# A change to a kernel

A Trainium2 kernel in raw Bass. Each change is traced through the code before it is run; then its result is given, and at the end why.

## The inputs

From the reference program:

~~~python
D_MODEL = 1024
BATCH = 1
SEQ = 512
DEPTH = 1
SB_HEADS = 8
SB_HEAD_DIM = 64
SB_WIDTH = SB_HEADS * SB_HEAD_DIM
MLA_HEADS = 8
MLA_NOPE_DIM = 64
MLA_ROPE_DIM = 32
MLA_V_DIM = 64
MLA_Q_RANK = 384
MLA_KV_RANK = 256
MLA_WIDTH = MLA_HEADS * MLA_V_DIM
MLA_QK_DIM = MLA_NOPE_DIM + MLA_ROPE_DIM
Q_BLOCK = 128
ROPE_BASE = 10000.0
EPS = 1e-6
SPLITS = (SB_WIDTH, SB_WIDTH, SB_WIDTH, SB_WIDTH,
          MLA_Q_RANK, MLA_KV_RANK, MLA_ROPE_DIM, MLA_WIDTH,
          D_MODEL, D_MODEL)
IN_WIDTH = int(sum(SPLITS))
SPLIT_POINTS = tuple(int(v) for v in np.cumsum(SPLITS)[:-1])
PLE_DIM = 256
MIX_WIDTH = D_MODEL
GDN_WIDTH = D_MODEL // 2
GDN_HEAD_DIM = 128
GDN_HEADS = GDN_WIDTH // GDN_HEAD_DIM
FOX_WIDTH = MIX_WIDTH - GDN_WIDTH
FOX_HEAD_DIM = 64
FOX_HEADS = FOX_WIDTH // FOX_HEAD_DIM
CONV_WIDTH = 4
CHUNK = 64
D_FF = -(-8 * D_MODEL // (3 * 256)) * 256
IN_SIZES = [3 * GDN_WIDTH, GDN_WIDTH, GDN_HEADS, GDN_HEADS, 3 * FOX_WIDTH, FOX_HEADS]
def setup_inputs(seed=0):
    out = dict(first_inputs(seed))
    for name, value in second_inputs(seed + 1).items():
        if name != "x":
            out[name + "_2"] = value
    return out
def setup_inputs(seed=0):
    import zlib
    import numpy as np
    out = dict(_drawn_inputs(seed))
    spreads = {}
    factors = {'b_ada': 7.882,
     'norm_gain': 8.0,
     'q_norm_gain': 8.0,
     'w_uq': 5.191,
     'kv_norm_gain': 8.0,
     'ple_norm_w_2': 3.625}
    for name, (base, spread) in spreads.items():
        noise = np.random.default_rng([zlib.crc32(name.encode()), seed]).standard_normal(out[name].shape)
        drawn = base * np.exp(spread * noise) if base else spread * noise
        out[name] = __import__('jax').numpy.asarray(drawn.astype(out[name].dtype))
    for name, factor in factors.items():
        out[name] = (out[name] * factor).astype(out[name].dtype)
    return out
~~~

## The kernel

This version passes the check below. Parts that the changes do not touch are left out, as marked.

~~~python
import math
from contextlib import ExitStack
import concourse.bass as bass
import numpy as np
from concourse import mybir
F32 = mybir.dt.float32
F32R = mybir.dt.float32r
I32 = mybir.dt.int32
BF16 = mybir.dt.bfloat16
ALU = mybir.AluOpType
ACT = mybir.ActivationFunctionType
AX = mybir.AxisListType
S = 512
D = 1024
NB = D // 128
# ... lines 16 to 20 left out
O_IDENT, O_NIDENT, O_ONES, O_NONES, O_TRI, O_COL = 0, 128, 256, 384, 512, 640
NCST = 648
R_MC, R_MS, R_MG = (128 * i for i in range(3))
NRC = 384
G_LM, G_LT = 0, 640
NGC = 768
V_NG, V_BA, V_AN, V_FN, V_PN, V_LN = 0, 8, 32, 40, 48, 56
V_QN, V_KN, V_GN, V_CV = 64, 67, 69, 70
# ... lines 29 to 36 stand in the diff
                ("kr", 0, 8, 96) if i == 5 else ("sz", i - 6, 8, 128), ("ada", 16 + i, 8, 128)]
    out += [("sz", i, 8, 128) for i in (2, 3)] + [("mz", i, 8, 128) for i in range(4)]
# ... lines 39 to 50 left out
    for m in range(NB):
# ... lines 52 to 54 left out
class Sig:
    def __init__(self, sem, keys, step=1):
        self.sem = sem
        self.at = {k: (n + 1) * step for n, k in enumerate(keys)}
    def __call__(self, key=0):
        return self.sem, self.at[key]
class Steps:
    def __init__(self, sem):
        self.sem, self.n = sem, 0
# ... lines 64 to 69 left out
    def wait_ge(self, sem, value):
        if self.met.get(id(sem), 0) < value:
            self.met[id(sem)] = value
            self.eng.wait_ge(sem, value)
NRAW, NHL, LOOK = 3, 4, 2
PIECES = {"pp": (4, 4), "uq": (3, 3, 2), "uk": (4,), "uv": (4,), "wa": (2,) * 4, "wb": (2,) * 4}
# ... lines 76 to 80 left out
KB_ORDER = (0, 1, 3, 2)
QB, QO = [1, 2, 1, 0], [384, 0, 0, 0]
# ... lines 83 to 88 stand in the diff
def delta_banks():
    order = []
# ... lines 91 to 137 left out
def build(nc, w_all, cst_d, rc_d, gc_d, rm_d, vec_d, x_d, c_d, pos_d, ada_d, p_d, out_d):
    PLAN = chunks()
    OFF, at = [], 0
# ... lines 141 to 149 left out
    with top:
        def sem(n):
            return top.enter_context(nc.semaphore(n))
        def sig(n, keys=(0,), step=1):
            return Sig(sem(n), keys, step)
        def sb(stack, name, shape, dt=F32):
            return stack.enter_context(nc.sbuf_tensor(name, shape, dt))
        PB = [top.enter_context(nc.psum_tensor(f"pb{i}", [128, 512], F32)) for i in range(8)]
        cst = sb(top, "cst", [128, NCST])
        vec = sb(top, "vec", [128, NVEC])
        xT = sb(top, "xT", [128, NB, S])
# ... lines 161 to 167 left out
        rsb = sb(top, "rsb", [128, S])
        tmpf = sb(top, "tmpf", [128, 2, S])
        mod = sb(top, "mod", [128, 24])
        sc8 = sb(top, "sc8", [128, 16])
        epsc = sb(top, "epsc", [128, 5])
        with ExitStack() as tmp:
            rcf = sb(tmp, "rcf", [128, NRC])
        ple = nc.dram_tensor("ple_scratch", (D, S), F32, kind="Internal").ap()
        one = ExitStack()
        zs = sb(one, "zs", [128, 8, S])
        cosk, sink = (sb(one, n, [128, S]) for n in ("cosk", "sink"))
        krs = sb(one, "krs", [96, S])
        gbt = sb(one, "gbt", [128, NB, S])
        hhi = sb(one, "hhi", [128, NB, S], F32R)
        hlo = sb(one, "hlo", [128, NB, S], F32R)
        gst = ExitStack()
# ... lines 184 to 193 stand in the diff
            rk = sb(pre, "rk", [128, S])
        with ExitStack() as s1:
            qp = sb(s1, "qp", [128, 8, S])
            kp = sb(s1, "kp", [128, 4, S])
            sbv = sb(s1, "sbv", [128, 4, S])
# ... lines 199 to 221 left out
        rowt = sb(k2, "rowt", [128, S])
# ... lines 223 to 227 left out
        cols = sb(k2, "cols", [128, 3, 4, 4])
        with ExitStack() as hs:
# ... lines 230 to 232 left out
            lg = sb(hs, "lg", [96, S])
            pr_ = sb(hs, "pr_", [96, 2])
# ... lines 235 to 266 left out
        s1c = cst[0:96, O_COL + 2:O_COL + 3]
        nat = rsb[:, :].rearrange("p (a b) -> p a b", a=4)
# ... lines 269 to 272 left out
        def cb(o):
            return cst[:, o:o + 128]
        def fr(ap):
            return ap.bitcast(F32)
        def vc(i, p0=0, p1=128):
            return vec[p0:p1, i:i + 1]
        def hh(x, h, t_):
            return x[:, h, 128 * t_:128 * t_ + 128]
        def bc4(i, h):
            return cols[:, i, :, h:h + 1].to_broadcast([128, 4, 128])
        def v3(x):
            return x.rearrange("p (a b) -> p a b", a=4)
        def c3_(o, src=None):
            src = cst if src is None else src
# ... lines 287 to 292 stand in the diff
            w = WN[i]
            hi, lo = (x[:, w % NHL, 0:kb * n].rearrange("p (k n) -> p k n", k=kb) for x in (whi, wlo))
            return hi, lo, w
# ... lines 296 to 298 left out
        CST, VEC, RCF, PIN, CIN, POS, GC, RM = (
            sig(n, step=16) for n in ("d_cst", "d_vec", "d_rcf", "d_p", "d_c", "d_pos", "d_gc", "d_rm"))
# ... lines 301 to 318 stand in the diff
                 [(r, m) for r in "wdp" for m in range(1, 7)])
        NT = sig("dve_normed", [("2", b) for b in range(8)] + [(r, b) for r in "wd" for b in range(8)])
# ... lines 321 to 327 stand in the diff
        MODS = sig("dve_mods", range(NB))
        ZPLE = sig("act_zple", range(8))
        QZERO = sig("pool_qzero", (0, 1))
        QPE, KPE, SBV = sig("act_qp", range(8)), sig("dve_kp", range(4)), sig("act_sbv", range(4))
# ... lines 332 to 350 left out
        COMB, FO = sig("dve_comb", range(4)), sig("act_fo", range(4))
        GBE, GBK, TGA = sig("dve_gbe", range(8)), sig("pe_gbk", range(4)), sig("act_tga", range(8))
# ... lines 353 to 362 stand in the diff
        L2S, L2N = sig("dve_l2s", range(8)), sig("dve_l2n", range(8))
        VZERO, YI, RG = sig("pool_vzero"), sig("pool_y", range(4)), sig("pool_rg", range(7))
        PD, AD, VD = (sig(n, keys) for n, keys in zip(("pe_delta", "act_delta", "dve_delta"), delta_order()))
# ... lines 366 to 371 stand in the diff
            return PROJ((name, idx, q))
        def used(w):
            name, idx = PLAN[WCH[w]][:2]
            return PROJ((name, idx, pieces(name, idx) - 1))
        def sync_program(e):
            S_ = Queue(e)
            loaded = [0]
            def load(upto):
                while loaded[0] < min(upto, len(PLAN)):
                    i = loaded[0]
                    if i >= NRAW:
                        name, idx = PLAN[i - NRAW][:2]
                        if name == "ada":
                            S_.wait_ge(*ADA(idx))
                        else:
                            S_.wait_ge(*WLO(WN[i - NRAW]))
                    _, _, kb, n = PLAN[i]
                    e.dma_start(raw[:, i % NRAW, 0:kb * n], w_all[OFF[i]:OFF[i] + 128 * kb * n].rearrange(
# ... lines 390 to 416 stand in the diff
                e.dma_start(plr[:, m, :], ple[128 * m + 512:128 * m + 640, :]).then_inc(PLIN[m + 4].sem, 16)
            for m in (0, 2, 3, 4, 1, 5, 6, 7):
                S_.wait_ge(*(FING(m) if m < 2 else FIN(m)))
                e.dma_start(out_d[m * 128:m * 128 + 128, :], xT[:, m, :]).then_inc(OUT.sem, 16)
            S_.wait_ge(*OUT(7))
        def pool_program(e):
            G = Queue(e)
            def rope_sum(key, dst, j):
                buf = (tmpf, sq)[j % 2]
                if j:
                    G.wait_ge(*ROPED(j - 2 if j > 1 else "kr"))
                G.wait_ge(*ROPEX(key))
                G.wait_ge(*ROPEY(key))
                e.tensor_tensor(dst, buf[64:96, 0, :], buf[64:96, 1, :], ALU.add).then_inc(ROPED.sem, 1)
            def sb_low(h):
                G.wait_ge(*QZERO(1))
                G.wait_ge(*SBHI(h))
                if h > 1:
                    G.wait_ge(*ROPED("kr"))
                if h:
# ... lines 437 to 443 stand in the diff
            G.wait_ge(*CST())
            e.tensor_scalar(ang[:, :], ang[:, :], cst[:, O_COL:O_COL + 1], None, ALU.mult).then_inc(GPS.sem, 1)
# ... lines 446 to 450 left out
            for step_ in (2048.0, 1.0):
                G.wait_ge(*GPS.tick())
                e.tensor_scalar(rn[:, :], ang[:, :], 1 / (2 * math.pi * step_), 12582912.0, ALU.mult, ALU.add
                                ).then_inc(GPS.sem, 1)
                G.wait_ge(*GPS.tick())
                e.tensor_scalar(rn[:, :], rn[:, :], 12582912.0, None, ALU.subtract).then_inc(GPS.sem, 1)
                for pt in parts:
                    G.wait_ge(*GPS.tick())
                    e.tensor_scalar(rk[:, :], rn[:, :], -step_ * pt, None, ALU.mult).then_inc(GPS.sem, 1)
                    G.wait_ge(*GPS.tick())
                    e.tensor_tensor(ang[:, :], ang[:, :], rk[:, :], ALU.add).then_inc(GPS.sem, 1)
# ... lines 462 to 469 stand in the diff
                e.memset(qp[64 - 64 * r:128 - 64 * r, :, :].rearrange("p (m r) n -> p m r n", r=2)[:, :, r, :], 0.0
                         ).then_inc(QZERO.sem, 1)
# ... lines 472 to 475 left out
            G.wait_ge(*ZA(3))
            G.wait_ge(*SBPV(3))
            for h in range(8):
                rope_sum(h, qc[64:96, h, :], h + 1)
            for m in range(8):
                G.wait_ge(*MG(m))
                e.dma_start(xT[:, m, :], x_d[m * 128:m * 128 + 128, :]).then_inc(XBACK[m].sem, 16)
            G.wait_ge(*NRM("r1"))
            G.wait_ge(*RSQ(("n12", "exp")))
# ... lines 485 to 487 left out
            G.wait_ge(*L2N(7))
            G.wait_ge(*GZ(3))
            e.memset(vn2[:, :, :], 0.0).then_inc(VZERO.sem, 1)
            G.wait_ge(*GC())
            for h in range(4):
                G.wait_ge(*VD(("nt", h)))
# ... lines 494 to 508 left out
        def tensor_program(e):
# ... lines 510 to 520 left out
            def project(name, idx, m, b, act, q=0, n0=0, k0=0, start=True, stop=True, mark=None):
                hi, lo, w = weights_of(name, idx)
                ah, al, key = act
                kn = hi.shape[1]
                T.wait_ge(*WLO(w))
                if start:
                    bank(b)
                for k in range(kn):
                    T.wait_ge(*LO(key(k0 + k)))
                    t = mm3(PB[b][0:m, :], hi[:, k, n0:n0 + m], lo[:, k, n0:n0 + m], ah[:, k0 + k, :], al[:, k0 + k, :],
                            start and k == 0, stop and k == kn - 1)
                    if mark and k < 4:
                        t.then_inc(mark.sem, 1)
                t.then_inc(PROJ.sem, 1)
            def project_group(chs, act, order=range(8), split=True):
                ah, al, key = act
                order = list(order)
                def high(name, idx, m, b, k):
                    hi, lo, w = weights_of(name, idx)
# ... lines 540 to 548 left out
                def low(name, idx, m, b, k):
                    hi, lo, w = weights_of(name, idx)
                    T.wait_ge(*LO(key(k)))
                    t = mm(PB[b][0:m, :], hi[:, k, 0:m], al[:, k, :], False, k == order[-1])
                    if k == order[-1]:
                        t.then_inc(PROJ.sem, 1)
# ... lines 555 to 564 left out
            def project_nat(name, banks, act):
                ah, al, key = act
                for c in range(4):
                    hi, lo, w = weights_of(name, c)
                    T.wait_ge(*WLO(w))
                    for q in range(2):
                        k = 2 * c + q
                        T.wait_ge(*LO(key(k)))
# ... lines 573 to 578 left out
            def sum_squares(b, key, src, more=None):
                bank(b)
                t = e.matmul(PB[b][:, :], ones, src, start=True, stop=more is None)
# ... lines 582 to 585 left out
                free[b] = [RSQ((key, "ln"))]
            def act1(k):
                return "1", k
            h1 = (hhi, hlo, act1)
            T.wait_ge(*CST())
            for b in range(NB):
# ... lines 592 to 606 stand in the diff
            def filler_a():
                for m in range(5):
                    project(*(("cq", m) if m < 3 else ("ckv", m - 3)), 128, 7, h1)
# ... lines 610 to 616 left out
                project("kr", 0, 96, 7, h1)
# ... lines 618 to 699 left out
            hi, lo, w = weights_of("uv", 0)
# ... lines 701 to 778 left out
            for m in range(8):
                b = m % 4
                project("wb", m // 2, 128, b, (hhi[:, 4:8, :], hlo[:, 4:8, :], lambda k: ("o", 4 + k)), n0=128 * (m % 2))
# ... lines 782 to 784 left out
            for m in range(8):
                b = 4 + m if m < 2 else (m - 2) % 4
                if m > 1:
                    project("wo", m, 128, b, mact)
# ... lines 789 to 792 left out
            def act2(k):
# ... lines 794 to 811 stand in the diff
            def spread(b, row, start, stop):
                sel = identR[:, row:row + 1].to_broadcast([128, 128])
                T.wait_ge(*LO(("r", 0)))
# ... lines 815 to 820 left out
            def filler_q():
                for m in range(12):
                    project("gqkv", m, 128, 7, h2)
# ... lines 824 to 1037 left out
        def scalar_program(e):
            A = Queue(e)
            split_to = [0]
            def copy(out, in_, **kw):
                return e.activation(out, in_, ACT.Copy, **kw)
            def conv(name, idx=0, look=LOOK):
                while split_to[0] < min(PIDX[name, idx] + 1 + look, len(PLAN)):
                    i = split_to[0]
                    split_to[0] += 1
                    if PLAN[i][0] == "ada":
                        continue
                    w, n = WN[i], PLAN[i][2] * PLAN[i][3]
                    A.wait_ge(*RAW(i))
                    if w >= NHL:
                        A.wait_ge(*used(w - NHL))
                    copy(whi[:, w % NHL, 0:n], raw[:, i % NRAW, 0:n]).then_inc(WHI.sem, 1)
            def root(dst, b, n, key, bias=eps_c, scale=0.0):
                A.wait_ge(*NRM(key))
# ... lines 1056 to 1061 stand in the diff
                if b > 1:
                    A.wait_ge(*XSS(b - 2))
                e.activation(sq[:, b % 2, :], xT[:, b, :], ACT.Square).then_inc(XSQ.sem, 1)
            A.wait_ge(*XSS(7))
            A.wait_ge(*EPSR())
# ... lines 1067 to 1085 stand in the diff
                if b > 1:
                    A.wait_ge(*LO(("1", b - 2)))
                e.activation(tmpf[:, b % 2, :], xT[:, b, :], ACT.Identity, scale=sc8[:, b:b + 1], bias=mod[:, b:b + 1]
# ... lines 1089 to 1094 stand in the diff
            e.activation(rn[:, :], ang[:, :], ACT.Abs).then_inc(ACS.sem, 1)
# ... lines 1096 to 1113 stand in the diff
            def filler_a():
                for m in range(5):
                    conv(*(("cq", m) if m < 3 else ("ckv", m - 3)))
                    if m == 3:
                        yield
                        A.wait_ge(*XR(7))
                        root(rsb[:, :], 6, 384, "cq")
# ... lines 1121 to 1123 left out
                    e.activation((ssq[:, :], sq[:, 1, :], sq[:, 0, :], ssq[:, :], sq[:, 0, :])[m], gbt[:, m, :], ACT.Square
# ... lines 1125 to 1205 left out
            def softmax_exp(f, h):
# ... lines 1207 to 1211 left out
                for qi in QI_ORDER:
                    d = P[:, PO[qi]:PO[qi] + QN[qi]]
                    src = PB[QB[qi]][:, QO[qi]:QO[qi] + QN[qi]] if f == "m" else d
# ... lines 1215 to 1266 left out
            for m in range(8):
# ... lines 1268 to 1271 left out
                copy(mhi[:, m, :], gbt[:, m, :]).then_inc(HI.sem, 1)
# ... lines 1273 to 1275 left out
            A.wait_ge(*VEC())
            A.wait_ge(*ROPED(7))
            for m in range(8):
# ... lines 1279 to 1285 left out
                e.activation(sq[:, 1, :] if m else ssq[:, :], xT[:, m, :], ACT.Square).then_inc(SQ.sem, 1)
                if m > 1:
                    A.wait_ge(*SS(("o", 2 * m - 1)))
                e.activation(sq[:, 0, :] if m else ssq2[:, :], xT[:, m, :], ACT.Square, scale=vc(V_N1 + m)
                             ).then_inc(SQ.sem, 1)
            root(sq[:, 0, :], 7, D, "n12", eps2_c)
            for b in range(NB):
                A.wait_ge(*NT(("2", b)))
                copy(hhi2[:, b, :], tmpf[:, b % 2, :]).then_inc(HI.sem, 1)
                if b == 0:
                    conv("fq", 2, 0)
# ... lines 1297 to 1303 stand in the diff
            for m in range(8):
                n = ("fq", m) if m < 4 else ("fk", m - 4)
                if m > 2:
                    conv(*n)
                A.wait_ge(*proj(*n))
# ... lines 1309 to 1320 stand in the diff
            A.wait_ge(*proj("fv", 3))
            for t_ in range(4):
                copy(fv[:, t_, :], PB[t_][:, :]).then_inc(FV.sem, 1)
            def make_cb(h):
# ... lines 1325 to 1327 left out
                copy(cbt2[:, h % 2, :], PB[6][:, :], scale=-1.0).then_inc(CB.sem, 1)
# ... lines 1329 to 1332 left out
            def filler_q():
                for m in range(12):
                    conv("gqkv", m)
                    A.wait_ge(*proj("gqkv", m))
                    if m > 1:
                        A.wait_ge(*GQ(m - 2))
                    copy(cbuf[:, m % 2, 3:S + 3], PB[7][:, :]).then_inc(CVE.sem, 1)
# ... lines 1340 to 1475 left out
        def vector_program(e):
            V = Queue(e)
            split_to = [0]
            def tt(out, a, b, op):
                return e.tensor_tensor(out, a, b, op)
            def stt(out, a, s, b, op0, op1):
                return e.scalar_tensor_tensor(out, a, s, b, op0, op1)
            def ada(n, w):
                V.wait_ge(*CIN())
                if n:
                    V.wait_ge(*ADA(n - 1))
                at = n if n >= 16 else n // 2 + 8 * (n % 2)
                e.tensor_tensor_reduce(out=junk[:, :], in0=w, in1=cbt[:, :], scale=1.0, scalar=0.0, op0=ALU.mult,
                                       op1=ALU.add, accum_out=mod[:, at:at + 1]).then_inc(ADA.sem, 1)
            def conv(name, idx=0, look=LOOK):
                while split_to[0] < min(PIDX[name, idx] + 1 + look, len(PLAN)):
                    i = split_to[0]
                    split_to[0] += 1
                    if PLAN[i][0] == "ada":
                        V.wait_ge(*RAW(i))
                        ada(PLAN[i][1], raw[:, i % NRAW, :])
                        continue
                    w, n = WN[i], PLAN[i][2] * PLAN[i][3]
                    V.wait_ge(*WHI(w))
                    tt(wlo[:, w % NHL, 0:n], raw[:, i % NRAW, 0:n], fr(whi[:, w % NHL, 0:n]), ALU.subtract
# ... lines 1501 to 1507 stand in the diff
            V.wait_ge(*CST())
            e.tensor_copy(bcst[:, 0, :], cb(O_IDENT))
            V.wait_ge(*RCF())
            for i in range(3):
                e.tensor_copy(bcst[:, i + 1, :], rcf[:, 128 * i:128 * i + 128])
            e.tensor_copy(rcst[:, 0, :], cb(O_NONES))
            e.tensor_copy(rcst[:, 2, :], cb(O_IDENT))
            e.tensor_copy(rcst[:, 1, :], cb(O_TRI)).then_inc(CONST.sem, 1)
            e.memset(epsc[:, 0:1], EPS)
            e.memset(epsc[:, 1:2], 1.0)
# ... lines 1518 to 1556 stand in the diff
                V.wait_ge(*tp)
                if j > 1:
                    V.wait_ge(*ROPED(j - 3 if j > 2 else "kr"))
                V.wait_ge(*ROPE())
                e.stream_shuffle(r0, x, SWAP).then_inc(DVS.sem, 1)
                tt(r1, x, cosk[64:96, :], ALU.mult).then_inc(ROPEX.sem, 1)
                V.wait_ge(*DVS.tick())
                tt(r0, r0, sink[64:96, :], ALU.mult).then_inc(ROPEY.sem, 1)
            def latent_normed(key, lo_, n_, g_):
                V.wait_ge(*RSQ((key, "exp")))
                for m in range(n_):
                    k = lo_ + m
                    V.wait_ge(*SQ(("c", k)))
                    stt(gbt[:, k, :], gbt[:, k, :], vc(g_ + m), rsb[:, :], ALU.mult, ALU.mult).then_inc(CQN.sem, 1)
            def filler_a():
                for m in range(5):
                    n = ("cq", m) if m < 3 else ("ckv", m - 3)
                    conv(*n)
                    V.wait_ge(*proj(*n))
                    e.tensor_copy(gbt[:, m, :], PB[7][:, :]).then_inc(CQ.sem, 1)
# ... lines 1577 to 1665 left out
            def softmax_max(f, h):
# ... lines 1667 to 1673 left out
                for qi in QI_ORDER:
                    src = PB[QB[qi]][:, QO[qi]:QO[qi] + QN[qi]]
# ... lines 1676 to 1739 left out
            V.wait_ge(*ADA(23))
            tt(mod[:, 16:24], mod[:, 16:24], vec[:, V_BA + 16:V_BA + 24], ALU.add).then_inc(DVS.sem, 1)
            V.wait_ge(*DVS.tick())
            e.tensor_scalar(mod[:, 16:24], mod[:, 16:24], 0.5, None, ALU.mult).then_inc(GATE.sem, 1)
            for m in range(8):
                conv("wb", m // 2)
                V.wait_ge(*proj("wb", m // 2, m % 2))
                V.wait_ge(*TGB(m))
                stt(gbt[:, m, :], gbt[:, m, :], 1.0, PB[m % 4][:, :], ALU.add, ALU.mult).then_inc(WBE.sem, 1)
# ... lines 1749 to 1755 stand in the diff
            for m in range(8):
# ... lines 1757 to 1760 left out
                V.wait_ge(*proj("wo", m))
                V.wait_ge(*XBACK[m]())
                stt(xT[:, m, :], PB[4 + m if m < 2 else (m - 2) % 4][:, :], mod[:, 16 + m:17 + m], xT[:, m, :], ALU.mult,
                    ALU.add).then_inc(TXR.sem, 1)
# ... lines 1765 to 1770 left out
            stt(ssq2[:, :], ssq[:, :], EPS, ssq2[:, :], ALU.mult, ALU.add).then_inc(SS.sem, 1)
            def normed(r, b, gain, rs):
                if b > 1:
# ... lines 1774 to 1780 stand in the diff
                low(("2", b), hlo2[:, b, :], tmpf[:, b % 2, :], hhi2[:, b, :])
# ... lines 1782 to 1784 left out
            tt(pr_[:, 0:1], vc(V_DT, 0, 96), vc(V_FB, 0, 96), ALU.add).then_inc(DVS.sem, 1)
            V.wait_ge(*ALX())
# ... lines 1787 to 1795 stand in the diff
                    V.wait_ge(*LG2())
                    tt(lg[:, :], lg[:, :], rowt[0:96, :], ALU.max).then_inc(DVS.sem, 1)
                    V.wait_ge(*DVS.tick())
                    e.tensor_scalar(lg[:, :], lg[:, :], pr_[:, 1:2], None, ALU.mult).then_inc(DVS.sem, 1)
                    V.wait_ge(*DVS.tick())
                    V.wait_ge(*RM())
                    e.tensor_tensor_scan(rowt[0:96, :], rmk[:, :], lg[:, :], 0.0, ALU.mult, ALU.add).then_inc(DVS.sem, 1)
                    V.wait_ge(*DVS.tick())
# ... lines 1804 to 1810 stand in the diff
                    for k in (2 * m - 8, 2 * m - 7):
# ... lines 1812 to 1820 stand in the diff
                for m in range(12):
# ... lines 1822 to 1826 left out
                    for j in range(3):
                        V.wait_ge(*DVS.tick())
                        t = stt(y, x[:, j:S + j], vc(V_CV + 4 * m + j), y, ALU.mult, ALU.add)
# ... lines 1830 to 2020 left out
def constants():
# ... lines 2022 to 2024 left out
    cst = np.zeros((128, NCST), np.float32)
# ... lines 2026 to 2047 left out
def blocks_of(w, cols, k0=0, kb=None):
# ... lines 2049 to 2051 left out
def weights(a):
    w_in, w_in2 = a["w_in"][0], a["w_in_2"][0]
    at = np.cumsum([0, 512, 512, 512, 512, 384, 256, 32, 512, 1024, 1024])
# ... lines 2055 to 2066 left out
    ada = np.ascontiguousarray(a["w_ada"][0].T)
# ... lines 2068 to 2129 left out
def layout(inputs):
    a = {k: np.asarray(v) for k, v in inputs.items()}
    cst, rc, gc, rm = constants()
# ... lines 2133 to 2148 left out
~~~

## The check

Each version is built for the chip and then run in the instruction-level simulator with its race detector on. The run must end, and the outputs must be finite and agree with the reference within bounds. A version can fail by a data race, a semaphore race, a deadlock, NaN or inf, wrong values, a read of memory that it has not written, or a refusal by the build. The simulator fills memory that was never written with NaN and refuses most reads of bytes that still belong to an earlier tile. The race detector takes semaphore waits and drains, with what follows from them, as order. Queue order serves between TensorE's matmuls and transposes, except in the row-tile case below; on another engine it does not order a compute instruction's write after an earlier compute instruction's read, whatever the distance. It also counts as data races, when nothing orders them, two engines on one PSUM bank and 32-partition quadrant, reads included; two matmuls from different row tiles of one tiling mode into one bank and quadrant; and two Pool instructions in which different Q7 cores both read or both write the same 16 partitions, the cores being counted from each operand's start partition. A wait on an engine's compute instruction covers its earlier compute instructions. Most reads of SBUF or PSUM bytes last written under another tensor's name are refused, padding included.

## Change 1, to the kernel above

~~~diff
--- before.py
+++ after.py
@@ -29,8 +29,8 @@
 V_DT, V_FB, V_AL, V_N1 = 118, 119, 120, 121
 NVEC = 129
 def chunks():
-    out = [("pp", 0, 2, 512), ("pp", 1, 2, 512)]
-    out += [("sbq", i, 8, 128) for i in range(4)] + [("sbk", i, 8, 128) for i in range(4)]
+    out = [("sbq", i, 8, 128) for i in range(4)] + [("pp", i, 2, 512) for i in range(2)]
+    out += [("sbk", i, 8, 128) for i in range(4)]
     out += [("sbv", i, 2, 512) for i in range(4)]
     for i in range(8):
         out += [(("cq", i, 8, 128) if i < 3 else ("ckv", i - 3, 8, 128)) if i < 5 else
@@ -83,6 +83,7 @@
 QN = [128, 256, 384, 512]
 PO = [896, 1024, 512, 0]
 QI_ORDER = (3, 2, 0, 1)
+SBK_BANK = (0, 1, 2, 7)
 TURNS = ((0, 3, 0), (1, 4, 0), (3, 4, 384), (2, 6, 0))
 SWAP = [(i + 16) % 32 for i in range(32)]
 LEVELS = [(lv, h) for lv in range(1, 6) for h in range(4)]
@@ -184,10 +185,10 @@
         cbt = sb(gst, "cbt", [128, D])
         junk = sb(gst, "junk", [128, D], BF16)
         with ExitStack() as pre:
+            adab = sb(pre, "adab", [128, 8, D])
             pf = sb(pre, "pf", [128, 2, S])
             phi = sb(pre, "phi", [128, 2, S], F32R)
             plo = sb(pre, "plo", [128, 2, S], F32R)
-            adab = sb(pre, "adab", [128, 8, D])
             posi = sb(pre, "posi", [128, S], I32)
             ang = sb(pre, "ang", [128, S])
             rn = sb(pre, "rn", [128, S])
@@ -287,6 +288,9 @@
             return src[:, o:o + 128].rearrange("p (a b) -> p a b", a=1).to_broadcast([128, 4, 128])
         def ada_rows(n):
             return ada_d[128 * (n // 2) + 1024 * (n % 2):128 * (n // 2) + 1024 * (n % 2) + 128, :]
+        def ada_slot(n):
+            r = n % 12
+            return adab[:, r, :] if r < 8 else gbt[:, 2 * r - 16:2 * r - 14, :].rearrange("p a b -> p (a b)")
         def weights_of(name, idx):
             i = PIDX[name, idx]
             _, _, kb, n = PLAN[i]
@@ -301,18 +305,18 @@
         XIN = [sig(f"d_x{b}", step=16) for b in range(NB)]
         XBACK = [sig(f"d_xx{b}", step=16) for b in range(NB)]
         RAWIN = [sig(f"d_raw{r}", range(r, len(PLAN), NRAW), 16) for r in range(NRAW)]
-        ADAIN = [sig(f"d_ada{r}", (r, r + 8), 16) for r in range(8)]
+        ADAIN = [sig(f"d_ada{r}", (r, r + 12), 16) for r in range(12)]
         PLST = sig("d_ple", range(8), 16)
         PLIN = [sig(f"d_pl{m}", step=16) for m in range(8)]
         OUT = sig("d_out", range(8), 16)
         WHI = sig("w_hi", range(len(WCH)))
         WLO = sig("w_lo", range(len(WCH)))
         PROJ = sig("pe_proj", [(PLAN[i][0], PLAN[i][1], q) for i in WCH for q in range(pieces(*PLAN[i][:2]))])
-        SPLITS = [("p", k) for k in range(2)] + [("1", k) for k in range(8)] + [("c", k) for k in range(5)]
+        SPLITS = [("1", k) for k in range(8)] + [("p", k) for k in range(2)] + [("c", k) for k in range(5)]
         SPLITS += [("o", k) for k in range(8)] + [("m", k) for k in range(8)] + [("2", k) for k in range(8)] + [("r", 0)]
         SPLITS += [("3", k) for k in (4, 5, 6, 7, 0, 1, 2, 3)] + [("w", k) for k in range(8)]
         SPLITS += [("a", k) for k in range(FFB)] + [("d", k) for k in range(8)]
-        HI, LO = sig("act_hi", SPLITS), sig("dve_lo", SPLITS)
+        HI, LOV, LOG = sig("act_hi", SPLITS), sig("dve_lo", SPLITS[8:]), sig("pool_lo", SPLITS[:8])
         SQ = sig("act_sq", [("c", k) for k in range(5)] + [("o", k) for k in range(16)] +
                  [(r, m) for r in "wdp" for m in range(8)])
         SS = sig("dve_ss", [("c", k) for k in (1, 2, 4)] + [("o", k) for k in range(2, 17)] +
@@ -321,7 +325,7 @@
         ACS, DVS, GPS = Steps(sem("act_step")), Steps(sem("dve_step")), Steps(sem("pool_step"))
         CONST, EPSR, ANG, ROPE = (sig(n) for n in ("dve_const", "dve_eps", "pool_ang", "dve_rope"))
         TRIG = sig("act_trig", ("sin", "cos"))
-        XSQ, XSS, XR = (sig(n, range(NB)) for n in ("act_xsq", "pe_xss", "dve_xr"))
+        XSQ, XSS, XR = (sig(n, range(NB)) for n in ("act_xsq", "pe_xss", "pool_xr"))
         RSQ = sig("act_rsqrt", [(k, s_) for k in ("x", "cq", "kv", "n12", "r1", *range(8), "ffn", "ple", "fin")
                                 for s_ in ("ln", "exp")])
         ADA = sig("dve_ada", range(24))
@@ -353,10 +357,9 @@
         WAE, TGB, WBE, MG = (sig(n, range(8)) for n in ("dve_wae", "act_tgb", "dve_wbe", "dve_mg"))
         GATE = sig("dve_gate")
         TXR = sig("dve_txr", [(r, m) for r in "owdp" for m in range(8)])
-        G12, ALX, ROW1, LG1, LG2, ROW2 = (
-            sig(n) for n in ("dve_g12", "act_al", "dve_row1", "dve_lg1", "act_lg2", "dve_row2"))
+        ROWS, ALX, LG2 = sig("dve_rows", ("gain", "row", "min", "scan", "nat", "col")), sig("act_al"), sig("act_lg2")
         FQK, TX1B, ROWT = sig("act_fqk", range(8)), sig("dve_tx1b", range(8)), sig("pe_rowt")
-        NAT, COL1, COLS, FV = sig("dve_nat"), sig("dve_col1"), sig("act_cols"), sig("act_fv", range(4))
+        COLS, FV = sig("act_cols"), sig("act_fv", range(4))
         CZERO, CVE, GQ = sig("pool_czero"), sig("act_cve", range(12)), sig("dve_gq", range(12))
         MQ, CBM, CB = sig("dve_mq", range(8)), sig("pe_cb", range(8)), sig("act_cb", range(8))
         GQS, GZ, GZS = sig("act_gqs", range(12)), sig("dve_gz", range(4)), sig("act_gzs", range(4))
@@ -366,6 +369,8 @@
         SG, GU = (sig(n, range(FFB)) for n in ("act_sg", "dve_gu"))
         PGT, PGM, XSC = sig("act_pgt", range(8)), sig("dve_pgm", range(8)), sig("act_xsc", range(2))
         FIN, FING = sig("dve_fin", (2, 3, 4, 5, 6, 7)), sig("pool_fin", range(2))
+        def LO(key):
+            return LOG(key) if key[0] == "1" else LOV(key)
         def RAW(i):
             return RAWIN[i % NRAW](i)
         def proj(name, idx=0, q=0):
@@ -390,27 +395,25 @@
                         "(p n) -> p n", p=128)).then_inc(RAWIN[i % NRAW].sem, 16)
                     loaded[0] += 1
             def load_ada(n):
-                if n >= 8:
-                    S_.wait_ge(*ADA(n - 8))
-                e.dma_start(adab[:, n % 8, :], ada_rows(n)).then_inc(ADAIN[n % 8].sem, 16)
+                if n >= 12:
+                    S_.wait_ge(*ADA(n - 12))
+                e.dma_start(ada_slot(n), ada_rows(n)).then_inc(ADAIN[n % 12].sem, 16)
             e.dma_start(cst[:, :], cst_d).then_inc(CST.sem, 16)
-            e.dma_start(vec[:, :], vec_d).then_inc(VEC.sem, 16)
-            e.dma_start(rcf[:, :], rc_d).then_inc(RCF.sem, 16)
-            for b in range(NB):
+            for b in (0, 2, 4, 6):
                 e.dma_start(xT[:, b, :], x_d[b * 128:b * 128 + 128, :]).then_inc(XIN[b].sem, 16)
+            for n in range(2):
+                load_ada(n)
+            load(3)
+            for n in range(2, 6):
+                load_ada(n)
+            load(4)
+            for n in range(6, 16):
+                load_ada(n)
             e.dma_start(pf[:, :, :], p_d.rearrange("(a p) n -> p a n", p=128)).then_inc(PIN.sem, 16)
-            load(3)
-            for n in range(8):
-                load_ada(n)
-            load(6)
+            load(9)
             for m in range(8):
                 S_.wait_ge(*ZPLE(m))
                 e.dma_start(ple[128 * m:128 * m + 128, :], zs[:, m, :]).then_inc(PLST.sem, 16)
-            for n in range(8, 14):
-                load_ada(n)
-            load(9)
-            for n in range(14, 16):
-                load_ada(n)
             load(len(PLAN))
             for m in range(4):
                 S_.wait_ge(*PGM(m))
@@ -437,7 +440,18 @@
                     G.wait_ge(*SBSUF(h - 1))
                 e.tensor_tensor(spl[:, 0:896], sp[:, h % 2, 0:896], fr(sph[:, 0:896]), ALU.subtract).then_inc(SBLO0.sem, 1)
             e.dma_start(cbt[:, :], c_d.to_broadcast([128, D])).then_inc(CIN.sem, 16)
+            e.dma_start(rcf[:, :], rc_d).then_inc(RCF.sem, 16)
             e.dma_start(posi[:, :], pos_d.to_broadcast([128, S])).then_inc(POS.sem, 16)
+            def x_scaled(b):
+                e.tensor_tensor(xT[:, b, :], xT[:, b, :], rsb[:, :], ALU.mult).then_inc(XR.sem, 1)
+            G.wait_ge(*RSQ(("x", "exp")))
+            x_scaled(0)
+            x_scaled(1)
+            for b in range(NB):
+                if b < 6:
+                    x_scaled(b + 2)
+                G.wait_ge(*HI(("1", b)))
+                e.tensor_tensor(hlo[:, b, :], tmpf[:, b % 2, :], fr(hhi[:, b, :]), ALU.subtract).then_inc(LOG.sem, 1)
             G.wait_ge(*POS())
             e.tensor_copy(ang[:, :], posi[:, :]).then_inc(GPS.sem, 1)
             G.wait_ge(*GPS.tick())
@@ -462,8 +476,8 @@
             lim = float(np.float32(3.1415925))
             G.wait_ge(*GPS.tick())
             e.tensor_scalar(ang[:, :], ang[:, :], lim, -lim, ALU.min, ALU.max).then_inc(ANG.sem, 1)
-            G.wait_ge(*ROPE())
-            G.wait_ge(*proj("pp", 1, 3))
+            G.wait_ge(*ANG())
+            G.wait_ge(*ADA(15))
             for r in range(2):
                 if r:
                     G.wait_ge(*QZERO(0))
@@ -592,15 +606,15 @@
                 T.wait_ge(*XSQ(b))
                 e.matmul(PB[7][:, :], ones, sq[:, b % 2, :], start=b == 0, stop=b == 7).then_inc(XSS.sem, 1)
             free[7] = [RSQ(("x", "ln"))]
-            for m in range(8):
-                project("pp", m // 4, 128, m % 4, (phi, plo, lambda k: ("p", k)), n0=128 * (m % 4))
-                free[m % 4] = [ZPLE(m)]
             project_group([("sbq", i, 128, i) for i in range(4)], h1)
             for m in range(4):
                 free[m] = [QPE(2 * m + 1)]
+            for m in range(8):
+                project("pp", m // 4, 128, 4 + m % 4, (phi, plo, lambda k: ("p", k)), n0=128 * (m % 4))
+                free[4 + m % 4] = [ZPLE(m)]
             for m in range(4):
-                project("sbk", m, 128, 4 + m, h1)
-                free[4 + m] = [KPE(m)]
+                project("sbk", m, 128, SBK_BANK[m], h1)
+                free[SBK_BANK[m]] = [KPE(m)]
             project_nat("sbv", [3, 4, 5, 6], h1)
             for t_ in range(4):
                 free[3 + t_] = [SBV(t_)]
@@ -794,18 +808,18 @@
                 return "2", k
             h2 = (hhi2, hlo2, act2)
             project_group([("small", 0, 96, 3), ("fq", 0, 128, 0), ("fq", 1, 128, 1), ("fq", 2, 128, 2)], h2)
-            free[3] = [ROW1()]
+            free[3] = [ROWS("row")]
             for m in range(8):
                 b = m if m < 3 else 4 + m % 4
                 if m > 2:
                     project(*(("fq", m) if m < 4 else ("fk", m - 4)), 128, b, h2)
                 free[b] = [FQK(m)]
-            T.wait_ge(*ROW2())
+            T.wait_ge(*ROWS("scan"))
             bank(7)
             for t_ in range(4):
                 t = e.transpose(PB[7][:, 128 * t_:128 * t_ + 128], rowt[:, 128 * t_:128 * t_ + 128], ident)
             t.then_inc(ROWT.sem, 1)
-            free[7] = [NAT()]
+            free[7] = [ROWS("nat")]
             project_nat("fv", [0, 1, 2, 3], h2)
             for t_ in range(4):
                 free[t_] = [FV(t_)]
@@ -1056,6 +1070,9 @@
                 e.activation(dst, PB[b][:, :], ACT.Ln, bias=bias, scale=1.0 / n).then_inc(RSQ.sem, 1)
                 A.wait_ge(*RSQ((key, "ln")))
                 e.activation(dst, dst, ACT.Exp, scale=-0.5, bias=scale).then_inc(RSQ.sem, 1)
+            for b in (1, 3, 5, 7):
+                e.dma_start(xT[:, b, :], x_d[b * 128:b * 128 + 128, :]).then_inc(XIN[b].sem, 16)
+            e.dma_start(vec[:, :], vec_d).then_inc(VEC.sem, 16)
             e.preload_act_table_set(EXPLN)
             for b in range(NB):
                 A.wait_ge(*XIN[b]())
@@ -1067,19 +1084,9 @@
             e.activation(rsb[:, :], PB[7][:, :], ACT.Ln, bias=eps_c, scale=1.0 / D).then_inc(RSQ.sem, 1)
             A.wait_ge(*RSQ(("x", "ln")))
             e.activation(rsb[:, :], rsb[:, :], ACT.Exp, scale=-0.5).then_inc(RSQ.sem, 1)
-            A.wait_ge(*PIN())
-            for k in range(2):
-                copy(phi[:, k, :], pf[:, k, :]).then_inc(HI.sem, 1)
-            conv("pp", 0)
-            A.wait_ge(*CONST())
-            for m in range(8):
-                if m == 4:
-                    conv("pp", 1, 1)
-                A.wait_ge(*proj("pp", m // 4, m % 4))
-                copy(zs[:, m, :], PB[m % 4][:, :], scale=0.5).then_inc(ZPLE.sem, 1)
-            conv("sbq", 0, 0)
+            conv("sbq", 2, 0)
             for b in range(NB):
-                if b == 3:
+                if b == 2:
                     conv("sbq", 3, 0)
                 A.wait_ge(*MODS(b))
                 A.wait_ge(*XR(b))
@@ -1089,6 +1096,24 @@
                              ).then_inc(ACS.sem, 1)
                 A.wait_ge(*ACS.tick())
                 copy(hhi[:, b, :], tmpf[:, b % 2, :]).then_inc(HI.sem, 1)
+            conv("sbq", 3)
+            A.wait_ge(*PIN())
+            for k in range(2):
+                copy(phi[:, k, :], pf[:, k, :]).then_inc(HI.sem, 1)
+            for m in range(4):
+                A.wait_ge(*proj("sbq", m))
+                for r in range(2):
+                    copy(qp[64 * r:64 * r + 64, 2 * m + r, :], PB[m][64 * r:64 * r + 64, :], scale=0.125
+                         ).then_inc(QPE.sem, 1)
+            A.wait_ge(*CONST())
+            for m in range(8):
+                if m % 4 == 0:
+                    conv("pp", m // 4)
+                A.wait_ge(*proj("pp", m // 4, m % 4))
+                copy(zs[:, m, :], PB[4 + m % 4][:, :], scale=0.5).then_inc(ZPLE.sem, 1)
+            for m in range(4):
+                conv("sbk", m)
+            conv("sbv", 1)
             e.preload_act_table_set(SILU)
             A.wait_ge(*ANG())
             e.activation(sink[:, :], ang[:, :], ACT.Sin).then_inc(TRIG.sem, 1)
@@ -1096,18 +1121,7 @@
             A.wait_ge(*ACS.tick())
             e.activation(cosk[:, :], rn[:, :], ACT.Sin, scale=-1.0, bias=hpi_c).then_inc(TRIG.sem, 1)
             e.preload_act_table_set(EXPLN)
-            conv("sbq", 3)
-            A.wait_ge(*ROPE())
-            A.wait_ge(*TRIG("cos"))
-            for m in range(4):
-                A.wait_ge(*proj("sbq", m))
-                for r in range(2):
-                    copy(qp[64 * r:64 * r + 64, 2 * m + r, :], PB[m][64 * r:64 * r + 64, :], scale=0.125
-                         ).then_inc(QPE.sem, 1)
-            for m in range(4):
-                conv("sbk", m)
-            for c in range(4):
-                conv("sbv", c)
+            conv("sbv", 3)
             A.wait_ge(*proj("sbv", 3))
             for t_ in range(4):
                 copy(sbv[:, t_, :], PB[3 + t_][:, :]).then_inc(SBV.sem, 1)
@@ -1297,7 +1311,7 @@
             root(rsb[:, :], 6, D, "r1")
             conv("fq", 2)
             e.activation(pr_[:, 1:2], vc(V_AL, 0, 96), ACT.Exp).then_inc(ALX.sem, 1)
-            A.wait_ge(*LG1())
+            A.wait_ge(*ROWS("min"))
             e.activation(lg[:, :], lg[:, :], ACT.Exp).then_inc(ACS.sem, 1)
             A.wait_ge(*ACS.tick())
             e.activation(lg[:, :], lg[:, :], ACT.Ln, bias=one_c[0:96, :]).then_inc(LG2.sem, 1)
@@ -1309,12 +1323,12 @@
                 copy(fqo[:, m, :] if m < 4 else fk[:, m - 4, :], PB[m if m < 3 else 4 + m % 4][:, :],
                      scale=0.125 if m < 4 else 1.0).then_inc(FQK.sem, 1)
                 if m == 4:
-                    A.wait_ge(*ROW2())
+                    A.wait_ge(*ROWS("scan"))
                     copy(rhi[:, :], rowt[:, :]).then_inc(HI.sem, 1)
-            A.wait_ge(*NAT())
+            A.wait_ge(*ROWS("nat"))
             e.activation(cols[:, 0, :, :], nat[:, :, 32:36], ACT.Exp)
             e.activation(cols[:, 2, :, :], nat[:, :, 96:100], ACT.Exp)
-            A.wait_ge(*COL1())
+            A.wait_ge(*ROWS("col"))
             e.activation(cols[:, 1, :, :], cols[:, 1, :, :], ACT.Exp).then_inc(COLS.sem, 1)
             for c in range(4):
                 conv("fv", c)
@@ -1501,7 +1515,7 @@
                        ).then_inc(WLO.sem, 1)
             def low(key, out, src, hi):
                 V.wait_ge(*HI(key))
-                tt(out, src, fr(hi), ALU.subtract).then_inc(LO.sem, 1)
+                tt(out, src, fr(hi), ALU.subtract).then_inc(LOV.sem, 1)
             def sum_in(r, k, src, dst):
                 V.wait_ge(*SQ((r, k)))
                 tt(dst, dst, src, ALU.add).then_inc(SS.sem, 1)
@@ -1518,39 +1532,35 @@
             e.memset(epsc[:, 2:3], math.log(128 ** -0.5))
             e.memset(epsc[:, 4:5], EPS * EPS)
             e.memset(epsc[:, 3:4], math.pi / 2).then_inc(EPSR.sem, 1)
-            V.wait_ge(*RSQ(("x", "exp")))
-            for b in range(NB):
-                tt(xT[:, b, :], xT[:, b, :], rsb[:, :], ALU.mult).then_inc(XR.sem, 1)
-            for k in range(2):
-                low(("p", k), plo[:, k, :], pf[:, k, :], phi[:, k, :])
-            conv("pp", 0)
-            conv("pp", 1, 1)
             V.wait_ge(*VEC())
             e.tensor_scalar(sc8[:, 0:8], vec[:, V_BA + 8:V_BA + 16], 1.0, None, ALU.add).then_inc(DVS.sem, 1)
             V.wait_ge(*DVS.tick())
             for b in range(NB):
-                if b == 3:
-                    conv("sbq", 3, 0)
                 for n in (2 * b, 2 * b + 1):
-                    V.wait_ge(*ADAIN[n % 8](n))
-                    ada(n, adab[:, n % 8, :])
+                    V.wait_ge(*ADAIN[n % 12](n))
+                    ada(n, ada_slot(n))
                 V.wait_ge(*ADA(2 * b + 1))
                 tt(mod[:, b:b + 1], mod[:, b:b + 1], vc(V_BA + b), ALU.add)
                 stt(sc8[:, b:b + 1], mod[:, 8 + b:9 + b], sc8[:, b:b + 1], vc(V_NG + b), ALU.add, ALU.mult
                     ).then_inc(MODS.sem, 1)
-                if b:
-                    low(("1", b - 1), hlo[:, b - 1, :], tmpf[:, (b - 1) % 2, :], hhi[:, b - 1, :])
-            low(("1", 7), hlo[:, 7, :], tmpf[:, 1, :], hhi[:, 7, :])
-            V.wait_ge(*TRIG("sin"))
-            e.tensor_scalar(sink[:, :], sink[:, :], cst[:, O_COL + 1:O_COL + 2], None, ALU.mult).then_inc(ROPE.sem, 1)
+                if b == 0:
+                    conv("sbq", 2, 0)
+                if b == 2:
+                    conv("sbq", 3, 0)
             conv("sbq", 3)
-            V.wait_ge(*TRIG("cos"))
+            for k in range(2):
+                low(("p", k), plo[:, k, :], pf[:, k, :], phi[:, k, :])
+            for k in range(2):
+                conv("pp", k)
             for m in range(4):
                 conv("sbk", m)
                 V.wait_ge(*proj("sbk", m))
-                e.tensor_copy(kp[:, m, :], PB[4 + m][:, :]).then_inc(KPE.sem, 1)
-            for c in range(4):
-                conv("sbv", c)
+                e.tensor_copy(kp[:, m, :], PB[SBK_BANK[m]][:, :]).then_inc(KPE.sem, 1)
+            conv("sbv", 1)
+            V.wait_ge(*TRIG("sin"))
+            e.tensor_scalar(sink[:, :], sink[:, :], cst[:, O_COL + 1:O_COL + 2], None, ALU.mult).then_inc(ROPE.sem, 1)
+            V.wait_ge(*TRIG("cos"))
+            conv("sbv", 3)
             def rope(key, j, b, tp):
                 buf = (tmpf, sq)[j % 2]
                 x, r0, r1 = PB[b][64:96, :], buf[64:96, 0, :], buf[64:96, 1, :]
@@ -1749,7 +1759,7 @@
                 V.wait_ge(*WBE(m))
                 tt(gbt[:, m, :], gbt[:, m, :], gax[:, m, :], ALU.add).then_inc(MG.sem, 1)
                 low(("m", m), mlo[:, m, :], gbt[:, m, :], mhi[:, m, :])
-            tt(sc8[:, 8:16], vec[:, V_N1:V_N1 + 8], vec[:, V_AN:V_AN + 8], ALU.mult).then_inc(G12.sem, 1)
+            tt(sc8[:, 8:16], vec[:, V_N1:V_N1 + 8], vec[:, V_AN:V_AN + 8], ALU.mult).then_inc(ROWS.sem, 1)
             conv("wo", 0)
             conv("wo", 1)
             V.wait_ge(*GATE())
@@ -1774,7 +1784,7 @@
                     V.wait_ge(*LO((r, b - 2)))
                 stt(tmpf[:, b % 2, :], xT[:, b, :], gain, rs, ALU.mult, ALU.mult).then_inc(NT.sem, 1)
             V.wait_ge(*RSQ(("n12", "exp")))
-            V.wait_ge(*G12())
+            V.wait_ge(*ROWS("gain"))
             V.wait_ge(*ROPED(7))
             for b in range(NB):
                 normed("2", b, sc8[:, 8 + b:9 + b], sq[:, 0, :])
@@ -1787,9 +1797,9 @@
             e.tensor_scalar(pr_[:, 1:2], pr_[:, 1:2], -1.0, None, ALU.mult)
             V.wait_ge(*DVS.tick())
             V.wait_ge(*proj("small"))
-            e.tensor_scalar(rowt[0:96, :], PB[3][0:96, :], pr_[:, 0:1], s1c, ALU.add, ALU.mult).then_inc(ROW1.sem, 1)
-            V.wait_ge(*ROW1())
-            e.tensor_scalar(lg[:, :], rowt[0:96, :], 40.0, None, ALU.min).then_inc(LG1.sem, 1)
+            e.tensor_scalar(rowt[0:96, :], PB[3][0:96, :], pr_[:, 0:1], s1c, ALU.add, ALU.mult).then_inc(ROWS.sem, 1)
+            V.wait_ge(*ROWS("row"))
+            e.tensor_scalar(lg[:, :], rowt[0:96, :], 40.0, None, ALU.min).then_inc(ROWS.sem, 1)
             for m in range(3, 8):
                 conv(*(("fq", m) if m < 4 else ("fk", m - 4)))
                 if m == 4:
@@ -1804,7 +1814,7 @@
                     c3 = rowt[0:32, :].rearrange("p (c j) -> p c j", j=64)
                     tt(rowt[96:128, :].rearrange("p (c j) -> p c j", j=64), c3[:, :, 63:64].to_broadcast([32, 8, 64]), c3,
                        ALU.subtract)
-                    e.tensor_copy(rowt[32:64, :], lg[32:64, :]).then_inc(ROW2.sem, 1)
+                    e.tensor_copy(rowt[32:64, :], lg[32:64, :]).then_inc(ROWS.sem, 1)
                     low(("r", 0), rlo[:, :], rowt[:, :], rhi[:, :])
                 if m > 3:
                     V.wait_ge(*RSQ(("r1", "exp")))
@@ -1812,9 +1822,9 @@
                         stt(xT[:, k, :], xT[:, k, :], vc(V_N1 + k), rsb[:, :], ALU.mult, ALU.mult).then_inc(TX1B.sem, 1)
             V.wait_ge(*ROWT())
             V.wait_ge(*TX1B(7))
-            e.tensor_copy(nat, PB[7][:, :].rearrange("p (a b) -> p a b", a=4)).then_inc(NAT.sem, 1)
-            V.wait_ge(*NAT())
-            tt(cols[:, 1, :, :], nat[:, :, 0:4], nat[:, :, 32:36], ALU.add).then_inc(COL1.sem, 1)
+            e.tensor_copy(nat, PB[7][:, :].rearrange("p (a b) -> p a b", a=4)).then_inc(ROWS.sem, 1)
+            V.wait_ge(*ROWS("nat"))
+            tt(cols[:, 1, :, :], nat[:, :, 0:4], nat[:, :, 32:36], ALU.add).then_inc(ROWS.sem, 1)
             for c in range(4):
                 conv("fv", c)
             def filler_q():
~~~

### Trace

1. The hunks, in diff order.
- `chunks()` puts the four `sbq` chunks before `pp`.
- `SBK_BANK = (0, 1, 2, 7)` is new.
- `adab` moves to the front of `pre`.
- `ada_slot` gives a ring of 12: eight slots in `adab`, four in `gbt`.
- `ADAIN` grows to 12 semaphores. `SPLITS` puts "1" first. `LO` becomes `LOV` (Vector) and `LOG` (Pool).
- `XR` moves to Pool, and `ROWS` merges six signals.
- Sync reorders its loads. ACT now loads odd `xT` blocks and `vec`; Pool loads `rcf`.
- Pool takes the x scaling and the "1" low splits. The `QZERO` waits change.
- TensorE runs `sbq`, then `pp` in banks 4..7, then `sbk` in 0, 1, 2, 7.
- ACT and Vector are reordered to match. ACT loses its `ROPE` and `TRIG("cos")` waits.

2. Semaphore count. `ADAIN` adds 4 and `LOG` adds 1. `G12, ROW1, LG1, ROW2, NAT, COL1` are six, replaced by one `ROWS`, which saves 5. The total is unchanged. `ROWS` keys follow the Vector order: gain, row, min, scan (at m == 4), nat, col. One engine makes all the increments, so each value has one meaning.

3. Ring slots. For r=8, `gbt[:, 0:2, :]` is 2*512 = 1024 floats, the width of a row; for r=11 it is `6:8`. `ada(8)` reads the bytes under the name `gbt`, which the DMA wrote under that name. Slots 0..3 are reused at n=12..15 behind `S_.wait_ge(*ADA(n - 12))`. Does the later `e.tensor_copy(gbt[:, m, :], ...)` race with the `ada` reads? Vector has waited on `ADA(15)` at b=7, so the write is ordered.

4. `qp`, `kp`, `sbv` over `adab`. They are 16+8+8 = 32 KiB, just `adab`'s 8*1024*4. Pool's memset of `qp` waits on `ANG` and `ADA(15)`. ACT's `qp` and `sbv` writes follow `MODS(7)`, which Vector issues after waiting on `ADA(15)`. Vector's `kp` writes follow its own `ADA(15)` wait. ACT writes `qp[64*r:64*r+64, 2*m+r]`; the memset takes the other half for the same parity, so the two are disjoint. `rcf`, closed with `tmp`, lies where `zs` starts; the `CONST` wait stays before ACT's `zs` copies.

5. First phase, checked for deadlock. Sync loads ada 0 and 1, then chunks 0..2, ada 2..5, and then `load(4)`, which waits on WLO(0). ACT's `conv("sbq", 2, 0)` splits chunks 0..2 after the rsqrt. Vector's b=0 needs only ada 0 and 1, then its `conv` gives WLO 0..2. At b=2 Vector needs ada 4 and 5, issued before that wait, and WHI(3). ACT reaches it at its own b=2 after MODS(0), MODS(1) and XR(0), XR(1). No circle here.

6. Pool against ACT. Pool scales blocks 0 and 1, then 2, and waits on HI(1,0). ACT at b=0 needs XR(0) and MODS(0). At b=2 ACT needs LO(1,0), which Pool gives after HI(1,0). A middle trip, b=4, has XR(4) issued in Pool's trip b=2. The last, b=7, needs XR(7), issued in trip 5. `tmpf[:, b % 2]` is rewritten only after `LO(("1", b - 2))`. `xT` is scaled after `RSQ(("x","exp"))`, an ACT instruction behind all the squares and all `XIN` waits. `rsb` is rewritten only after `XR(7)`. Both Pool operations are SBUF-only on 128 partitions from 0, so each core keeps its own 16 partitions, as the Trainium skill's GPSIMD Engine Reference maps them.

7. Split signals. `LOG` carries ("1",0..7) and `LOV` starts at ("p",0). Vector's first `low` calls are p0 and p1, after `conv("sbq", 3)`. ACT issues HI for "1" eight times, then for "p" twice, as the new `SPLITS` says. `pf` is read by Vector after `HI(("p", k))`, behind ACT's `PIN` wait. Later `tmpf` writes by Vector's `rope` wait on a projection, and TensorE had waited on LOG before the projections.

8. Chunks 4..13. Index 4 (`pp` 0) needs used(0) = PROJ sbq0, which needs LO(1,*) from Pool and WLO 0..3: all available. Sync's `load(9)` waits last on WLO(5) for i=8. Vector's `conv("sbq", 3)` reaches index 5 from ACT's same call, and nothing there needs a `ZPLE`. Index 9 loads after `ZPLE(7)`; ACT first asks for it in `conv("sbk", 1)`, after all `zs` copies. Index 13 needs used(9) = PROJ sbk3, which needs WLO(9) from Vector's `conv("sbk", 1)` onward. Vector's `conv("sbk", 3)` goes only to index 11. The chain advances.

9. Banks. `pp` in 4..7: bank 7 is freed by `RSQ(("x","ln"))`, and the second round by `ZPLE(0..3)`. `sbk` takes 0, 1, 2 after `QPE(1, 3, 5)` and 7 after `ZPLE(7)`. `sbv` takes 3 after `QPE(7)` and 4..6 after `ZPLE(4..6)`. Vector's read of `PB[SBK_BANK[m]]` waits on the matching projection. PROJ keys follow PLAN: sbq, pp, sbk, sbv, and TensorE issues in that order.

10. Constants. `RCF` is now on Pool's queue with no wait ahead of it, so Vector's `EPSR` still comes before ACT's Ln. `vec` from ACT's queue is waited on by `VEC`. A DMA issued by ACT is legal HWDGE by the Trainium skill's DMA page.

11. The removed `A.wait_ge(*TRIG("cos"))`. ACT's cosine reads `rn`, about 16 KiB past the end of `sbv`. Could a later ACT write into a tensor there run unordered with that read? KPE now precedes Vector's `TRIG("cos")` wait, so KPE no longer carries it. TensorE's reuse of banks 3..6 waits on `SBV`, an ACT instruction after the cosine, and Vector's WLO for `cq` 0 follows its own `TRIG("cos")`. Reads of `ang` are covered by `ACS.tick()` before the cosine. The tensors after `sbv` and the first attention writes are left out, so no fault can be shown here. Writers on Pool and Vector are covered: `sb_low` waits on `SBHI`, and Vector waits on `TRIG("cos")`.

12. Weighing. Semaphores, banks, the 12-slot ring, aliasing and both load chains close on printed lines. The riskiest new access is the ada rows in `gbt` and in the memory of `qp`, closed by the `ADA(15)` waits. What remains is the `rn` reuse by ACT, whose deciding lines are not printed; if it fails, it fails as a data race. The forecast is a pass.

Verdict before the run: it passes the check (chance of passing: 74 in 100).

### Result

The version passed the check. It also gave the right result on a Trainium2 chip.

## Why change 1 passed

A near version failed with a data race:

~~~text
RaceCondition: Serialization hazard (Pool instruction with Q7 core 4 writing SBUF partitions 64-79 then Pool instruction with Q7 core 0 writing SBUF partitions 64-79): the earlier instruction is Pool instruction #47 and engine Pool is only synchronized with Pool instructions through #46 when the current instruction issues; two Q7 cores both reading, or both writing, the same 16 SBUF partitions at the same time can corrupt data and hang the Pool engine (seen on trn2 hardware). Make the Pool engine wait for the earlier instruction's completion before it issues the current one.
Earlier instruction:
[cut]
~~~

From that version to this one:

~~~diff
--- before.py
+++ after.py
@@ -477,4 +477,5 @@
             G.wait_ge(*GPS.tick())
             e.tensor_scalar(ang[:, :], ang[:, :], lim, -lim, ALU.min, ALU.max).then_inc(ANG.sem, 1)
+            G.wait_ge(*ANG())
             G.wait_ge(*ADA(15))
             for r in range(2):
~~~

The easiest place to break is Pool's `qp` memset after the angle arithmetic. For r=0 it writes `qp[64:128]`. By the check's rule the Q7 cores count from the operand's start partition, so core 0 writes partitions 64-79. The preceding `e.tensor_scalar(ang[:, :], ang[:, :], lim, -lim, ALU.min, ALU.max)` starts at partition 0, so there core 4 writes 64-79. The Trainium skill's GPSIMD page says consecutive Pool instructions are no barrier between cores, and asks for a wait on the producer's completion semaphore where a core depends on another core's write.

In the old kernel `G.wait_ge(*ROPE())` supplied that wait indirectly: Vector increments ROPE after `TRIG("sin")`, which ACT issues after its wait on ANG. The change removes it, and `ADA(15)` cannot replace it, since Vector reaches `ADA(15)` without waiting on ANG. The added `G.wait_ge(*ANG())` restores the order.

The near version differs only by lacking that line. Its message reports core 4, then core 0, writing partitions 64-79, with Pool synchronized only through #46 while the earlier instruction is #47. The cut message does not name the pair, but the printed lines do: the `GPS.tick()` wait before this `tensor_scalar` covers every earlier Pool instruction, and the first memset is the next Pool instruction after it. For r=1, `G.wait_ge(*QZERO(0))` orders the two memsets.

The trace in hindsight. The forecast was right, but the reason that mattered was only half reached. Step 4 notes that the memset "waits on ANG and ADA(15)", yet uses the waits for reuse of `adab` bytes; it never counts Q7 cores from the memset's start partition 64. Step 6 counts cores only for the scaling and low-split operations, which start at 0. Step 12 credits `ADA(15)` alone.



Step 11 rested on left-out lines: the tensors laid over `rn` and the first attention writes. The run settles for the simulator that no race is reported there; the chip run gave the right result as well. The load chains of steps 5 and 8 and the banks of step 9 hold as traced.

To carry over. When a change replaces the wait between two Pool instructions, count the Q7 cores from each operand's start partition, and check that some remaining wait still covers the earlier Pool instruction, directly or through other engines.
